# A change to a kernel

A Trainium2 kernel in raw Bass for eight cores. Each change is traced through the code before it is run; then its result is given, and at the end why.

## The inputs

From the reference program:

~~~python
D_MODEL = 2048
BATCH = 1
SEQ = 16384
DEPTH = 1
MIX_WIDTH = D_MODEL
A_HEAD_DIM = 128
A_WIDTH = MIX_WIDTH // 2
A_HEADS = A_WIDTH // A_HEAD_DIM
A_PATTERNS = ((128, 1), (512, 4), (2048, 16))
B_HEAD_DIM = 64
B_WIDTH = MIX_WIDTH - A_WIDTH
B_HEADS = B_WIDTH // B_HEAD_DIM
B_KV_HEADS = 2
B_GROUP = B_HEADS // B_KV_HEADS
B_KV_WIDTH = B_KV_HEADS * B_HEAD_DIM
B_WINDOW = 128
IN_WIDTH = 3 * A_WIDTH + B_WIDTH + 2 * B_KV_WIDTH
FF_MULTIPLE = 256
D_FF = ((8 * D_MODEL + 3 * FF_MULTIPLE - 1) // (3 * FF_MULTIPLE)) * FF_MULTIPLE
BLOCK = 128
ROPE_THETA = 10000.0
ALPHA = (2 * DEPTH) ** 0.25
BETA = (8 * DEPTH) ** -0.25
LN_EPS = 1e-5
RMS_EPS = 1e-6
kernel_name = "hymba_dilated_sinkswa_deepnorm_swiglu"
def setup_inputs(seed: int = 0) -> dict:
    key = jax.random.key(seed)
    ks = jax.random.split(key, 14)
    f32 = jnp.float32
    x = jax.random.normal(ks[0], (BATCH, SEQ, D_MODEL), f32)
    col_scale = jnp.asarray(np.concatenate([
        np.ones(2 * A_WIDTH, np.float32), np.full(A_WIDTH, BETA, np.float32),
        np.ones(B_WIDTH + B_KV_WIDTH, np.float32), np.full(B_KV_WIDTH, BETA, np.float32)]))
    w_in = jax.random.normal(ks[1], (DEPTH, D_MODEL, IN_WIDTH), f32) * (D_MODEL ** -0.5) * col_scale
    b_in = 0.02 * jax.random.normal(ks[2], (DEPTH, IN_WIDTH), f32)
    sinks = 0.5 * jax.random.normal(ks[3], (DEPTH, B_HEADS), f32)
    g_mix_a = 1.0 + 0.02 * jax.random.normal(ks[4], (DEPTH, A_WIDTH), f32)
    g_mix_b = 1.0 + 0.02 * jax.random.normal(ks[5], (DEPTH, B_WIDTH), f32)
    w_out = jax.random.normal(ks[6], (DEPTH, MIX_WIDTH, D_MODEL), f32) * (MIX_WIDTH ** -0.5) * BETA
    ln1_g = 1.0 + 0.02 * jax.random.normal(ks[7], (DEPTH, D_MODEL), f32)
    ln1_b = 0.02 * jax.random.normal(ks[8], (DEPTH, D_MODEL), f32)
    w_up = jax.random.normal(ks[9], (DEPTH, D_MODEL, 2 * D_FF), f32) * (D_MODEL ** -0.5) * BETA
    w_down = jax.random.normal(ks[10], (DEPTH, D_FF, D_MODEL), f32) * (D_FF ** -0.5) * BETA
    ln2_g = 1.0 + 0.02 * jax.random.normal(ks[11], (DEPTH, D_MODEL), f32)
    ln2_b = 0.02 * jax.random.normal(ks[12], (DEPTH, D_MODEL), f32)
    return {"x": x, "w_in": w_in, "b_in": b_in, "sinks": sinks, "g_mix_a": g_mix_a,
            "g_mix_b": g_mix_b, "w_out": w_out, "ln1_g": ln1_g, "ln1_b": ln1_b,
            "w_up": w_up, "w_down": w_down, "ln2_g": ln2_g, "ln2_b": ln2_b}
~~~

## The kernel

This version passes the check below. Parts that the changes do not touch are left out, as marked.

~~~python
import math
from contextlib import ExitStack
import numpy as np
import concourse.bass as bass
import concourse.mybir as mybir
from concourse.bass_utils import run_bass_kernel_spmd
F32 = mybir.dt.float32
BF16 = mybir.dt.bfloat16
AF = mybir.ActivationFunctionType
ALU = mybir.AluOpType
NCORES = 8
S = 16384
D = 2048
TOK = S // NCORES
KC = D // 128
# ... lines 16 to 20 left out
RMS_EPS = 1e-6
TS = 512
# ... lines 23 to 29 left out
    def wait_ge(self, sem, value):
        if value > self.passed.get(sem, 0):
            self.passed[sem] = value
            self.eng.wait_ge(sem, value)
# ... lines 34 to 42 left out
TILES = projection_tiles()
NO = {t: n for n, t in enumerate(TILES)}
TURNED = ("k0", "kh", "kb", "q", "k1")
# ... lines 46 to 52 left out
TURN_NO = running(TURNED)
ACT_NO = running(TURNED + ("vh", "vb"))
# ... lines 55 to 76 left out
LEAD, STEPS_B = 25, 64
ATT_B = [0] * 104
for si_ in range(STEPS_B):
    ATT_B[LEAD + (si_ + 1) * (95 - LEAD) // STEPS_B - 1] += 1
# ... lines 81 to 90 stand in the diff
SCALE_STEP = [int(6.0 + i * 8.5 / 16 + (0.2 if i < 8 else 0.4)) for i in range(16)]
CUT = KC - 3
TAIL = [(n, h) for n in range(CUT) for h in range(2)] + [(n, h) for h in range(2) for n in range(CUT, KC)]
LN1_STEP = [[int(2.1 + i * per) for i in range(16)] for per in (14 / 16, 14 / 16, 12 / 16)]
XS_STEP = [12, 12, 13, 14, 14, 14, 15, 15]
XS_DOWN = [17 + i // 2 for i in range(20)]
def build(debug=False):
# ... lines 98 to 114 left out
    gmix_d = dt("gmix", [128, KC], F32, kind="ExternalInput").ap()
# ... lines 116 to 124 left out
    with stack:
        ARENA_EL = 106400
        arena = stack.enter_context(nc.sbuf_tensor("arena", [128, ARENA_EL], BF16))
        PB = [stack.enter_context(nc.psum_tensor("pb%d" % i, [128, 512], F32)) for i in range(7)]
        PT = stack.enter_context(nc.psum_tensor("pt", [128, 1024], BF16))
        banks = [PB[i][:, :] for i in range(7)] + [PT[:, :].bitcast(F32)]
        def sem(name):
            return stack.enter_context(nc.semaphore(name))
        def sems(name, n):
            return [sem("%s%d" % (name, i)) for i in range(n)]
        def at(o, n, dty):
            nel = n * (2 if dty == F32 else 1)
            assert o + nel <= ARENA_EL, (o, nel)
            v = arena[:, o:o + nel]
            return v.bitcast(F32) if dty == F32 else v
# ... lines 140 to 147 left out
        IDENT, PERMA, PERMB, ONES = (cst[:, i * 128:(i + 1) * 128] for i in range(4))
        binb = take(NCH_IN, F32)
        gmix = take(KC, F32)
# ... lines 151 to 155 left out
        pre = ring(512, BF16, 2)
# ... lines 157 to 163 left out
        wsl = ring(KC * 128, BF16, 5)
        t1 = ring(512, F32, 2)
        t2 = take(512, F32)
# ... lines 167 to 175 left out
        vw_x3 = at(o_rb + 8192 + 3 * KC * 512, KC * 512, BF16)
        vw_w = at(o_w, KC * 512, BF16)
        spill_k = [at(o_rb + 8192 + 2 * KC * 512 + i * 512, 512, BF16) for i in range(16)]
        spill_v = [at(o_w + i * 512, 512, BF16) for i in range(12)]
        spill_o = [at(o_h + 4096 + i * 512, 512, BF16) for i in range(8)]
        halo_x = at(o_h, 4 * KC * 512, BF16).rearrange("p (t k c) -> p t k c", t=4, k=KC)
# ... lines 182 to 194 left out
        kT = ring(2 * TOK, BF16, 2)
        vblk = ring(69 * 128, BF16, 2)
        qr = ring(512, BF16, 3)
        p6 = take(6 * 512, BF16)
        pba = [p6[:, i * 512:(i + 1) * 512] for i in range(6)]
        lsb = ring(512, F32, 2)
        k1 = [take(17 * 128, BF16), at(o_bva, 17 * 128, BF16)]
        maskA = at(o_w + 2 * KC * 128, 12 * 512, BF16)
        qa = [at(h_base + i * 512, 512, BF16) for i in range(2)]
        psum = [[at(h_base + 1024 + (3 * i + j) * 512, 512, BF16) for j in range(3)] for i in range(2)]
        cur["o"] = h_base + FC * ROW
        o_xr = cur["o"]
        xr = ring(TS, F32, 4)
        o_r8 = cur["o"]
        sq = ring(TS, BF16, 2)
        zb = ring(TS, BF16, 2)
        rs = ring(TS, F32, 2)
        acc = [[at(o_r8 + (2 * h + i) * ROW, TS, F32) for i in range(2)] for h in range(2)]
        o_wk = cur["o"]
        wk = ring(TS, F32, 4)
# ... lines 215 to 221 stand in the diff
        tmp1 = at(o_ab, TS, F32)
        o_w2 = cur["o"]
        w2 = ring(FC * 128, BF16, 2) + [at(o_wk, FC * 128, BF16)]
        mc = [[at(o_w2 + FC * 128 + (2 * h + i) * ROW, TS, F32) for i in range(2)] for h in range(2)]
        o_x = cur["o"]
        xt = [ring(TS, BF16, KC) for t in range(2)]
        zr = ring(TS, F32, KC)
        zx = [at(o_x + i * ROW, TS, F32) for i in range(KC)]
        sq1 = take(TS, F32)
        za = zr + [at(h_base + i * ROW, TS, F32) for i in range(4)]
        hrow = [at(h_base + (f + 12) % FC * ROW, 2 * TS, BF16) for f in range(FC)]
        yt_o = (h_base + 4 * ROW, o_w2)
        yt = [[at(o + c * TS, TS, BF16) for c in range(KC)] for o in yt_o]
        wo = [at(h_base + (12 + 2 * n) * ROW, KC * 128, BF16) for n in range(KC)]
        wv = [at(h_base + (20 + 4 * i) * ROW, KC * 256, BF16) for i in range(2)]
        o_z = o_x + 2 * KC * TS
        a11, a12, a21, a22 = (at(o_x + i * 4096, 4096, BF16) for i in range(4))
        s1, s2, s5 = (at(o_z + i * ROW, 4096, BF16) for i in (12, 8, 4))
        s6, s7 = a21, a12
        u1, u6 = (at(o_sg + i * ROW, 1024, BF16) for i in range(2))
        u3, u4, u7 = (at(o_xr + i * ROW, 1024, BF16) for i in range(3))
        c22 = [at(o_r8 + i * ROW, TS, F32) for i in range(2)]
        m2s, c11 = (at(o_r8 + i * ROW, TS, F32) for i in (2, 3))
        g21 = xr[3]
        zrow = [at(h_base + i * ROW, TS, F32) for i in range(12)]
        w_in, xh_in, xo_in = sems("w_in", 9), [sems("xh_in%d_" % t, 2) for t in range(4)], sems("xo_in", 4)
        ropeA_in, ropeB_in = sems("ropeA_in", 4), sems("ropeB_in", 4)
        cst_in, binb_in, bva_in, small_in = sem("cst_in"), sem("binb_in"), sem("bva_in"), sem("small_in")
        vx3_in, vrb_in, vww_in = sem("vx3_in"), sem("vrb_in"), sem("vww_in")
        maskA_in, maskB_in = sem("maskA_in"), sem("maskB_in")
# ... lines 252 to 254 left out
        y_in, wo_in, xr_in = sems("y_in", 2), sems("wo_in", 4), sems("xr_in", 4)
        wk_out, wk_in, zd_out = sems("wk_out", 6), sems("wk_in", 4), sems("zd_out", 4)
        w2_in, wv_in, out_out = sems("w2_in", 3), sems("wv_in", 2), sem("out_out")
        acc_full, acc_act, acc_val = sem("acc_full"), sem("acc_act"), sem("acc_val")
        rot_full, rope_dve = sem("rot_full"), sem("rope_dve")
        vt_full, vt_copied, gmix_set, esink_set = sem("vt_full"), sem("vt_copied"), sem("gmix_set"), sem("esink_set")
        sb_full, sb_exp, sb_mask = sem("sb_full"), sem("sb_exp"), sem("sb_mask")
        ob_full, lb_sum, lb_inv, yb_set = sem("ob_full"), sem("lb_sum"), sem("lb_inv"), sem("yb_set")
        q_full, q_dve, k1_set = sem("q_full"), sem("q_dve"), sem("k1_set")
# ... lines 264 to 270 stand in the diff
        xs_dve, xs_pool, gate_set, h_set = (sem(n) for n in ("xs_dve", "xs_pool", "gate_set", "h_set"))
        dn_full, r_set, zz_set, zsq_set, acc_set = (sem(n) for n in ("dn_full", "r_set", "zz_set", "zsq_set", "acc_set"))
        cast_set, tot_full, ln2_dve, ln2_act, ln2_pool, mc_set = (
            sem(n) for n in ("cast_set", "tot_full", "ln2_dve", "ln2_act", "ln2_pool", "mc_set"))
        pe, act, dve, pool, sp = Prog(nc.tensor), Prog(nc.scalar), Prog(nc.vector), Prog(nc.gpsimd), Prog(nc.sync)
        scale_a, scale_b = 1.0 / math.sqrt(128.0), 1.0 / math.sqrt(64.0)
        def x_cols(half, tt, kc, lo, hi):
            if half == 0:
                return xh[tt][kc // 8][:, (kc % 8) * 512 + lo:(kc % 8) * 512 + hi]
            return xo[tt][:, kc * 512 + lo:kc * 512 + hi]
# ... lines 281 to 284 left out
        def like(ap, dst):
            return ap if len(dst.shape) == 2 else ap.rearrange("p (a b) -> p a b", a=dst.shape[1])
        def turned_to(n):
# ... lines 288 to 293 left out
                return kbh
            if kind == "kb":
                return by_block(kTB, b)
# ... lines 297 to 304 stand in the diff
            kt = kT[h % 2]
            own, halo, blk = kt[:, TOK:2 * TOK], kt[:, 0:TOK], k1[h % 2]
            p2 = lambda j: own[:, 512 * k + 128 * j:512 * k + 128 * j + 128] if j >= 0 else halo[:, 512 * k + 384:512 * k + 512]
# ... lines 308 to 319 left out
            segs = [(p1(b0 - 1), b0, 0, 32, ("c", 32 * b0))]
            segs += [(p1(b), b + 1, 32 + 64 * (b - b0), 64, ("c", 32 * b)) for b in range(b0, b0 + 7)]
            return segs + [(p1(b0 + 7), b0 + 8, 480, 32, ("c", 32 * (b0 + 7)))]
        def query_view(t, where, n):
            return by4(t)[:, where[1], :] if where[0] == "a" else t[:, where[1]:where[1] + n]
        def y0_of(r):
            return yt[0][r // 4] if r % 4 == 0 else yro[(r - r // 4 - 1) % 4]
        def pe_turn(n):
            r = TURN_NO[n] - 1
            w = 128 if TILES[n][0] == "kh" else 512
            perm = PERMA if TILES[n][0] in ("k0", "k1") else PERMB
            pe.wait_ge(cst_in, 16)
# ... lines 332 to 338 stand in the diff
            before = before_of(n)
            if n == 169:
                pe.wait_ge(q_dve, 3)
            elif before >= 0 and TILES[before][0] in VALUES:
                pe.wait_ge(acc_val, VAL_NO[before])
            elif before >= 0:
                pe.wait_ge(acc_act, ACT_NO[before])
            after_turn = n > 0 and n != 168 and TILES[n - 1][0] in TURNED
            if kind in VALUES:
# ... lines 348 to 355 left out
                for kc in range(KC):
                    ins = nc.tensor.matmul(pb, x_cols(half, tt, kc, s0, s0 + 128), w[:, kc * 512:(kc + 1) * 512],
                                           start=(kc == 0), stop=(kc == KC - 1))
                ins.then_inc(acc_full, 1)
            else:
                s, load = slot_of(kind, a)
                w = wsl[s]
                pe.wait_ge(w_in[s], 16 * load)
                for kc in range(KC):
                    if kind in ("kh", "vh"):
                        o, x = pb[:, 0:128].rearrange("p (a b) -> p a b", a=4), halo_x[:, :, kc, 480:512]
                    elif kind == "k0":
                        if kc % 8 == 0:
                            pe.wait_ge(xh_in[b][kc // 8], 16)
# ... lines 370 to 376 left out
                    ins = nc.tensor.matmul(o, w[:, kc * 128:(kc + 1) * 128], x, start=(kc == 0), stop=(kc == KC - 1))
                ins.then_inc(acc_full, 1)
            if after_turn:
                pe_turn(n - 1)
        def pe_tiles_together():
            for half in range(2):
                pe.wait_ge(xh_in[1][half], 16)
                for n in TOGETHER:
# ... lines 385 to 388 left out
                    for kc in range(8 * half, 8 * half + 8):
                        ins = nc.tensor.matmul(banks[bank_of(n)], wsl[s][:, kc * 128:(kc + 1) * 128],
# ... lines 391 to 397 left out
        def pe_turn_v():
            pe.wait_ge(acc_act, ACT_NO[NO["vb", 0, 3]])
            for i in range(3):
                if i:
                    pe.wait_ge(vt_copied, i)
                for j in range(min(8, 17 - 8 * i)):
                    b = 8 * i + j - 1
                    src = vbh if b < 0 else vTB[:, 128 * b:128 * b + 128]
                    ins = nc.tensor.transpose(PT[:, j * 128:(j + 1) * 128], src, IDENT)
                ins.then_inc(vt_full, 1)
        def pe_score_b(si):
# ... lines 409 to 411 left out
            pe.wait_ge(rope_dve, 3 * TURN_NO[NO["q", 4 * g + 3, 3]])
            pe.wait_ge(vt_copied, 3)
            for e in range(2):
                s = 2 * si + e
                lo, hi = 64 * e, 64 * e + 64
                kk = kbh[lo:hi, :] if kb < 0 else kTB[lo:hi, 128 * kb:128 * kb + 128]
                if s >= 3:
                    pe.wait_ge(sb_exp, s - 2)
                nc.tensor.matmul(sB[s % 3].rearrange("p (a w) -> p a w", w=32), kk, qv[lo:hi, :, 32 * qb:32 * qb + 32],
                                 start=True, stop=True).then_inc(sb_full, 1)
        def pe_value_b(si):
# ... lines 423 to 425 left out
            if prev and si >= 2:
                pe.wait_ge(lb_sum, si // 2)
# ... lines 428 to 432 left out
            for e in range(2):
                ins = nc.tensor.matmul(PB[6][64 * e:64 * e + 64, :], ONES[:, 0:64], pb4[(2 * si + e) % 4],
                                       start=prev, stop=not prev, skip_group_check=True)
            ins.then_inc(ob_full, 1)
        def pe_query(r, lo, hi):
            h, k = r // 4, r % 4
            s, load = slot_of("qa", h)
            if lo == 0:
                pe.wait_ge(w_in[s], 16 * load)
# ... lines 442 to 452 stand in the diff
        def pe_score_a(u):
            r, i = u // 6, u % 6
            h = r // 4
            pe.wait_ge(kT_in[h % 2], 16 * (h // 2 + 1))
            pe.wait_ge(q_dve, 4 * r + 4)
            if i in (2, 3):
# ... lines 459 to 474 stand in the diff
            r, i = u // 6, u % 6
            h = r // 4
            ob, p_ = OA[r % 2], pba[i]
# ... lines 478 to 481 left out
            elif i == 0 and r == 1:
                pe.wait_ge(acc_act, ACT_NO[169])
            elif i == 0:
                pe.wait_ge(ya_set, r - 1)
            segs = segments(u)
            v_ = vblk[h % 2]
            for j, (keys, vi, o, n, where) in enumerate(segs):
                ins = nc.tensor.matmul(query_view(ob, where, n), v_[:, vi * 128:(vi + 1) * 128], p_[:, o:o + n],
                                       start=(i == 0 and j == 0), stop=(i == 5 and j == len(segs) - 1), skip_group_check=True)
            ins.then_inc(pv_full, 1)
        def pe_sums_a(r):
            pe.wait_ge(ps_set, 3 * r + 3)
# ... lines 494 to 520 stand in the diff
        def stat_banks(i):
            return (banks[3], banks[4]) if i % 2 == 1 else (banks[5], banks[6])
        def pe_stats(k):
            t, n = k // KC, k % KC
            s0, s1 = stat_banks(t)
            pe.wait_ge(st_set, 2 * (k + 1))
            if n == 0 and t == 0:
                pe.wait_ge(la_inv, 64)
                pe.wait_ge(ya_set, 32)
            elif n == 0 and t == 1:
                pe.wait_ge(sa_exp, 192)
            elif n == 0:
                pe.wait_ge(ln1_dve, 32 * (t - 1))
            nc.tensor.matmul(s0, ONES, zb[k % 2], start=(n == 0), stop=(n == KC - 1))
            nc.tensor.matmul(s1, ONES, sq[k % 2], start=(n == 0), stop=(n == KC - 1)).then_inc(st_full, 1)
# ... lines 536 to 539 left out
        def up_block(g, b):
            p, f = g // FC, g % FC
            w = wv[f] if g < 2 else w2[f % 2]
            return w[:, b * 1024:(b + 1) * 1024]
# ... lines 544 to 556 stand in the diff
                ins = nc.tensor.matmul(banks[n % 3], wo[n][:, kc * 128:(kc + 1) * 128], yt[t % 2][kc],
                                       start=(begins and kc == lo), stop=(ends and kc == hi - 1))
            if ends:
                ins.then_inc(o_full, 1)
        def pe_up(g, j):
            ba, bb, bc, bd = banks[0], banks[1], banks[2], banks[7]
            pb, w, x = ((ba, u1, s1), (bb, up_block(g, 0), s2), (bc, up_block(g, 3), s5), (bd, u6, s6), (ba, u7, s7),
                        (bb, u4, a22), (bc, u3, a11))[j]
            p = g // FC
            if j == 0:
# ... lines 567 to 572 left out
                if f_of(g) == 0 and p == 0:
                    pe.wait_ge(z_set, 64)
                    pe.wait_ge(rt_set, 16)
# ... lines 576 to 596 left out
            for kc in range(8):
                ins = nc.tensor.matmul(pb, w[:, kc * 128:(kc + 1) * 128], x[:, kc * TS:(kc + 1) * TS],
# ... lines 599 to 608 left out
        def pe_down(p, i, n, h, lo, hi):
# ... lines 610 to 620 left out
            for fc in range(lo, hi):
                ins = nc.tensor.matmul(banks[i % 3], w[:, fc * 128:(fc + 1) * 128], hrow[fc][:, h * TS:(h + 1) * TS],
                                       start=(fc == 0), stop=(fc == FC - 1), skip_group_check=True)
            if hi == FC:
                ins.then_inc(dn_full, 1)
        def pe_program():
# ... lines 627 to 646 left out
            for u in range(200):
                r, i = u // 6, u % 6
                if u < 192:
# ... lines 650 to 657 left out
                        pe_value_a(u - 3)
                    if i == 3 and r:
                        pe_sums_a(r - 1)
                if u == 191:
                    for v in (189, 190, 191):
                        pe_value_a(v)
                for j in range(8):
                    if SQ_A[j] == u - 1:
                        pe_square_sum(0, 8 + j)
# ... lines 667 to 675 stand in the diff
                    if t == 0 and n < 3:
                        pe_out_part(t, n, 0, 8, False, True)
                    else:
                        pe_out_part(t, n, 0, KC, True, True)
# ... lines 680 to 705 left out
        def act_evict(n):
# ... lines 707 to 709 left out
            src = banks[bank_of(n)][:, 0:w]
            act.wait_ge(binb_in, 16)
            act.wait_ge(acc_full, n + 1)
            if kind in TURNED:
                r = TURN_NO[n] - 1
                dst = pre[r % 2][:, 0:w]
                if r >= 2:
                    act.wait_ge(rot_full, r - 1)
                    act.wait_ge(rope_dve, 3 * (r - 2) + 1)
            else:
                dst = vbh if kind == "vh" else by_block(vTB, b)
            nc.scalar.activation(out=dst, in_=like(src, dst), func=AF.Identity, bias=binb[:, ch:ch + 1],
                                 scale=1.0).then_inc(acc_act, 1)
        def act_exp_b(si):
            for e in range(2):
# ... lines 725 to 728 left out
                nc.scalar.activation(out=pb4[s % 4], in_=sB[s % 3], func=AF.Exp, scale=scale_b).then_inc(sb_exp, 1)
        def act_inverse_b(b):
            l_ = lsb4[b % 2]
            act.wait_ge(lb_sum, b + 1)
            nc.scalar.activation(out=l_, in_=l_, func=AF.Ln).then_inc(lb_inv, 1)
            act.wait_ge(lb_inv, 2 * b + 1)
            nc.scalar.activation(out=l_, in_=l_, func=AF.Exp, scale=-1.0).then_inc(lb_inv, 1)
        def act_exp_a(u):
            r, i = u // 6, u % 6
            act.wait_ge(sa_full, u + 1)
            if u < 6:
                act.wait_ge(ob_full, 64)
                act.wait_ge(yb_set, 32)
# ... lines 742 to 748 stand in the diff
                act.wait_ge(sa_full, 6 * (r - 2) + 4)
            nc.scalar.copy(out=qa[r % 2].rearrange("p (a m) -> p a m", a=4), in_=by4(qr[r % 3])).then_inc(qa_set, 1)
        def act_inverse_a(r):
            l_ = lsb[r % 2]
            act.wait_ge(l_full, r + 1)
            if r >= 2:
                act.wait_ge(ya_set, r - 1)
            nc.scalar.activation(out=l_, in_=LA, func=AF.Ln).then_inc(la_inv, 1)
            act.wait_ge(la_inv, 2 * r + 1)
            nc.scalar.activation(out=l_, in_=l_, func=AF.Exp, scale=-1.0).then_inc(la_inv, 1)
# ... lines 759 to 769 stand in the diff
            else:
                dst = rq[j % 2]
                act.wait_ge(y_in[t % 2], 16 if t == 1 else 16 * (t // 2 + 1))
                act.wait_ge(ss_full, 16 * t + j - 1)
            nc.scalar.activation(out=dst, in_=yt[t % 2][c], func=AF.Square).then_inc(sqa_set, 1)
        def act_root(t, g):
            e = 4 * t + 2 * (1 - g)
            act.wait_ge(ss_full, 16 * t + 8 * (2 - g))
            if t:
# ... lines 779 to 785 stand in the diff
        def act_stats(k):
            z = z_of(k // KC, k % KC)
            act.wait_ge(z_set, k + 1)
            if k < 2:
                act.wait_ge(ss_full, 16)
            else:
                act.wait_ge(st_full, k - 1)
            nc.scalar.copy(out=zb[k % 2], in_=z).then_inc(st_set, 1)
            nc.scalar.activation(out=sq[k % 2], in_=z, func=AF.Square).then_inc(st_set, 1)
        def act_finish(c, scratch):
# ... lines 796 to 799 left out
            nc.scalar.activation(out=vr, in_=vr, func=AF.Ln, bias=LN_EPS, scale=1.0).then_inc(fin_act, 1)
            act.wait_ge(fin_act, 3 * c + 2)
            nc.scalar.activation(out=vr, in_=vr, func=AF.Exp, scale=-0.5).then_inc(fin_act, 1)
# ... lines 803 to 807 left out
        def act_ln1(t, n):
            k, (s, use) = 16 * t + n, ln1_slot(t, n)
            act.wait_ge(ln1_dve, 2 * k + 2)
            if t < 2:
                nc.scalar.activation(out=xt[t][n], in_=wk2[s], func=AF.Identity, bias=lnp[:, 1, n:n + 1],
                                     scale=lnp[:, 0, n:n + 1]).then_inc(x_set, 1)
            nc.scalar.dma_start(out=x1s_d[n, :, t * TS:(t + 1) * TS], in_=wk2[s]).then_inc(wk_out[s], 16)
        def act_up_copy(g, i):
            src, dst = ((banks[0], c22[g % 2]), (banks[1], m2s), (banks[2], c11))[i]
            act.wait_ge(m_full, 7 * g + i + 1)
            if g == 0:
                act.wait_ge(st_full, 64)
                act.wait_ge(sc_set, 64)
# ... lines 821 to 828 left out
            nc.scalar.copy(out=dst, in_=src).then_inc(copy_set, 1)
# ... lines 830 to 839 left out
        def act_residual(j):
# ... lines 841 to 843 left out
            nc.scalar.activation(out=xr[k % 4], in_=xr[k % 4], func=AF.Identity, bias=lnp[:, 1, n:n + 1],
                                 scale=lnp[:, 0, n:n + 1]).then_inc(r_set, 1)
        def act_reload(j):
# ... lines 847 to 849 left out
            nc.scalar.activation(out=xt[t % 2][n], in_=wk[j % 4], func=AF.Identity, bias=lnp[:, 1, n:n + 1],
                                 scale=lnp[:, 0, n:n + 1]).then_inc(x_set, 1)
# ... lines 852 to 881 left out
        def act_ln2(m):
# ... lines 883 to 885 left out
            nc.scalar.activation(out=z, in_=z, func=AF.Identity, bias=lnp[:, 3, n:n + 1],
                                 scale=lnp[:, 2, n:n + 1]).then_inc(ln2_act, 1)
            act.wait_ge(ln2_act, m + 1)
            nc.scalar.dma_start(out=outT_d[n, :, t * TS:(t + 1) * TS], in_=z).then_inc(wk_out[m % 4], 16)
# ... lines 890 to 894 left out
        def act_tail(h, n):
# ... lines 896 to 900 left out
            nc.scalar.activation(out=z, in_=z, func=AF.Identity, bias=lnp[:, 3, n:n + 1],
                                 scale=lnp[:, 2, n:n + 1]).then_inc(ln2_act, 1)
        def act_program():
# ... lines 904 to 906 left out
            nc.scalar.activation(out=esink, in_=esink, func=AF.Exp).then_inc(esink_set, 1)
# ... lines 908 to 918 left out
            for u in range(200):
# ... lines 920 to 923 left out
                if u >= 6 and u % 6 == 4 and u < 192:
                    act_inverse_a(u // 6 - 1)
                if u % 6 == 5 and u < 186:
# ... lines 927 to 938 stand in the diff
                    act_root(0, 0)
            for t in range(NT):
                for n in range(KC):
# ... lines 942 to 963 left out
            for i in range(32):
# ... lines 965 to 967 left out
                nc.scalar.dma_start(out=z_d[n, :, h * TS:(h + 1) * TS], in_=zz_of(0, n, h)).then_inc(zd_out[i % 4], 16)
# ... lines 969 to 1000 left out
            for m in range(16):
                act_tail(1, m)
        def dve_turn(n):
# ... lines 1004 to 1010 stand in the diff
            elif kind in ("kb", "q"):
                tab = ropeB[b]
                dve.wait_ge(ropeB_in[b], 16)
# ... lines 1014 to 1016 left out
            if n >= 168:
                dve.wait_ge(q_dve, 4)
            dve.wait_ge(acc_act, ACT_NO[n])
            nc.vector.tensor_tensor(out=a_, in0=p_, in1=tab[:, 0:w], op=ALU.mult).then_inc(rope_dve, 1)
            dve.wait_ge(rot_full, r + 1)
            dve.wait_ge(rope_dve, 3 * r)
            nc.vector.tensor_tensor(out=b_, in0=q_, in1=tab[:, w:2 * w], op=ALU.mult).then_inc(rope_dve, 1)
# ... lines 1024 to 1029 left out
            dst = turned_to(n)
            dve.wait_ge(rope_dve, 3 * r + 2)
            nc.vector.tensor_tensor(out=dst, in0=like(a_, dst), in1=like(b_, dst), op=ALU.add).then_inc(rope_dve, 1)
        def dve_value(n):
            kind, g, m = TILES[n]
            c = 16 * g + m
            if kind == "v0":
                dst = spill_v[c % 12]
                dve.wait_ge(v0_out[c // 4 % 3], 64 * (c // 12))
            else:
                dst = spill_o[c % 8]
# ... lines 1041 to 1043 left out
            nc.vector.tensor_tensor(out=dst, in0=banks[bank_of(n)], in1=bva[:, g * 512:(g + 1) * 512],
                                    op=ALU.add).then_inc(acc_val, 1)
        def dve_mask_b(si):
# ... lines 1047 to 1049 left out
            for e in range(2):
                s = 2 * si + e
                dve.wait_ge(sb_exp, s + 1)
                nc.vector.tensor_tensor(out=pb4[s % 4], in0=pb4[s % 4], in1=maskB[:, mi * 512:(mi + 1) * 512],
                                        op=ALU.mult).then_inc(sb_mask, 1)
        def dve_sums_b(b):
# ... lines 1056 to 1059 left out
            nc.vector.tensor_tensor(out=l_.rearrange("p (j q) -> p j q", j=4), in0=PB[6][:].rearrange("p (j q) -> p j q", j=4),
                                    in1=sink, op=ALU.add).then_inc(lb_sum, 1)
        def dve_finish_b(b):
            g, qb, l_ = b // 16, b % 16, lsb4[b % 2]
            yv = q4[g].rearrange("p (a w) -> p a w", w=512)[:, :, 32 * qb:32 * qb + 32]
            dve.wait_ge(lb_inv, 2 * b + 2)
            nc.vector.tensor_tensor(out=yv, in0=PB[5][:].rearrange("p (a w) -> p a w", w=32),
                                    in1=l_.rearrange("p (a w) -> p a w", w=32), op=ALU.mult).then_inc(yb_set, 1)
# ... lines 1068 to 1074 stand in the diff
                dve.wait_ge(binb_in, 16)
                dve.wait_ge(q_full, r + 1)
                dve.wait_ge(q_dve, 4 * r)
                dve.wait_ge(rope_dve, 3 * TURN_NO[169 if r else 167])
                nc.vector.scalar_tensor_tensor(out=a_, in0=qb_, scalar=bias, in1=cs, op0=ALU.add,
                                               op1=ALU.mult).then_inc(q_dve, 1)
                nc.vector.scalar_tensor_tensor(out=b_[0:64, :], in0=qb_[64:128, :], scalar=bias[64:128], in1=sn[64:128, :],
                                               op0=ALU.add, op1=ALU.mult).then_inc(q_dve, 1)
            elif part == 1:
                nc.vector.scalar_tensor_tensor(out=b_[64:128, :], in0=qb_[0:64, :], scalar=bias[0:64], in1=sn[0:64, :],
                                               op0=ALU.add, op1=ALU.mult).then_inc(q_dve, 1)
            else:
                if r < 3:
                    dve.wait_ge(ob_full, 64)
                else:
                    dve.wait_ge(sa_full, 6 * (r - 2))
                dve.wait_ge(q_dve, 4 * r + 3)
                nc.vector.tensor_tensor(out=qr[r % 3], in0=a_, in1=b_, op=ALU.subtract).then_inc(q_dve, 1)
        def dve_turn_k(h, c):
            dve.wait_ge(kT_in[h % 2], 16 * (h // 2 + 1))
            if h < 2:
                dve.wait_ge(sb_full, 128)
            else:
                dve.wait_ge(sa_full, 24 * (h - 1))
            src = kT[h % 2]
            if c == 0:
                nc.vector.tensor_copy(out=k1[h % 2][:, 0:128].rearrange("p (c i) -> p c i", c=4),
                                      in_=src[:, 0:TOK].rearrange("p (c w) -> p c w", c=4)[:, :, 480:512]).then_inc(k1_set, 1)
            nc.vector.tensor_copy(out=k1[h % 2][:, 128:].rearrange("p (b c i) -> p c b i", b=16, c=4)[:, c, :, :],
                                  in_=src[:, TOK + 512 * c:TOK + 512 * c + 512].rearrange("p (b i) -> p b i",
                                                                                          b=16)).then_inc(k1_set, 1)
        def dve_mask_a(u):
# ... lines 1107 to 1109 left out
            dve.wait_ge(sa_exp, u + 1)
            nc.vector.tensor_tensor(out=pba[i], in0=pba[i], in1=maskA[:, mi * 512:(mi + 1) * 512],
                                    op=ALU.mult).then_inc(sa_mask, 1)
        def dve_product(r):
            c = r - r // 4 - 1
            if r % 4 and c >= 4:
# ... lines 1116 to 1131 stand in the diff
            dve.wait_ge(gmix_set, 1)
            dve.wait_ge(rt_set, 4 * t + 2 * (1 - g) + 2)
            nc.vector.scalar_tensor_tensor(out=yt[t % 2][c], in0=yt[t % 2][c], scalar=gmix[:, c:c + 1], in1=rs[g],
                                           op0=ALU.mult, op1=ALU.mult).then_inc(sc_set, 1)
        def dve_out(k):
            dve.wait_ge(xr_in[k % 4], 16 * (k // 4 + 1))
            dve.wait_ge(o_full, k + 1)
            nc.vector.scalar_tensor_tensor(out=z_of(k // KC, k % KC), in0=xr[k % 4], scalar=ALPHA, in1=banks[k % KC % 3], op0=ALU.mult,
                                           op1=ALU.add).then_inc(z_set, 1)
        def dve_finish(c, scratch):
# ... lines 1142 to 1146 left out
            nc.vector.tensor_scalar(out=mu, in0=mu, scalar1=1.0 / D, scalar2=None, op0=ALU.mult).then_inc(fin_dve, 1)
            dve.wait_ge(fin_act, 3 * c + 1)
            nc.vector.scalar_tensor_tensor(out=vr, in0=vr, scalar=1.0 / D, in1=scratch, op0=ALU.mult,
                                           op1=ALU.subtract).then_inc(fin_dve, 1)
        def dve_ln1(t, n):
# ... lines 1152 to 1154 left out
            if k < 6:
                dve.wait_ge(ss_full, 16)
# ... lines 1157 to 1160 left out
            nc.vector.tensor_tensor(out=wk2[s], in0=wk2[s], in1=vr, op=ALU.mult).then_inc(ln1_dve, 1)
        def dve_up(g, i):
# ... lines 1163 to 1169 left out
            elif i == 2:
                dve.wait_ge(comb_set, 6 * g + 2)
                dve.wait_ge(m_full, 7 * g + 4)
                nc.vector.tensor_tensor(out=t_, in0=t_, in1=banks[7], op=ALU.add).then_inc(comb_set, 1)
            elif i == 3:
                dve.wait_ge(m_full, 7 * g + 5)
                nc.vector.tensor_tensor(out=c11, in0=banks[0], in1=m2s, op=ALU.subtract).then_inc(comb_set, 1)
# ... lines 1177 to 1193 left out
        def dve_weights(g, i):
            b11, b12, b21, b22 = (up_block(g, b) for b in range(4))
            dst, x, y, op, product = ((u1, b11, b22, ALU.add, 1), (u6, b11, b12, ALU.add, 4), (u7, b21, b22, ALU.add, 5),
# ... lines 1197 to 1217 left out
        def dve_x_sum(p, i, q):
            dst, x, y, op = (v if e == 3 else v[:, q * 1024:(q + 1) * 1024] for e, v in enumerate(x_sum(i)))
# ... lines 1220 to 1270 left out
        def dve_tail(h, n):
# ... lines 1272 to 1278 left out
            nc.vector.tensor_tensor(out=z, in0=z, in1=vr, op=ALU.mult).then_inc(ln2_dve, 1)
        def dve_program():
            for n in range(HALO):
                if n and TILES[n - 1][0] in TURNED:
                    dve_turn(n - 1)
                if n == 48:
                    dve.wait_ge(small_in, 64)
                    nc.vector.tensor_scalar(out=gmix, in0=gmix, scalar1=32.0, scalar2=None, op0=ALU.mult).then_inc(gmix_set, 1)
# ... lines 1287 to 1309 left out
            for part in range(3):
                dve_query(0, part)
            for c in range(4):
                dve_turn_k(0, c)
            dve_turn(168)
            dve_turn(169)
            for u in range(200):
                r, i = u // 6, u % 6
# ... lines 1318 to 1336 stand in the diff
            for t in range(NT):
                for n in range(KC):
                    if t and n == 0:
# ... lines 1340 to 1418 left out
        def pool_y(t, lo, hi):
            dst = at(yt_o[t % 2] + lo * TS, (hi - lo) * TS, BF16).rearrange("p (c w) -> p c w", w=TS)
# ... lines 1421 to 1427 left out
        def pool_sums_a(r, j):
# ... lines 1429 to 1434 left out
            dst, two = psum[r % 2][(0, 2, 1)[j]], p6[:, 1024 * j:1024 * j + 1024]
            if j == 1:
                pair, dst = two.rearrange("p (t a m) -> p t a m", t=2, a=4), by4(dst)
            else:
                w = 128 if j == 0 else 32
                pair, dst = two.rearrange("p (n t w) -> p t n w", t=2, w=w), dst.rearrange("p (n w) -> p n w", w=w)
            nc.gpsimd.tensor_tensor(out=dst, in0=pair[:, 0, :, :], in1=pair[:, 1, :, :], op=ALU.add).then_inc(ps_set, 1)
        WK_ALL = [16 * c for c in (22, 22, 21, 21)]
        def pool_x_sums(i):
            dst, x, y, op = x_sum(i)
# ... lines 1445 to 1599 left out
        def sp_residual(k):
# ... lines 1601 to 1607 left out
            if k < 64:
                src = xres_d[k % KC, :, k // KC * TS:(k // KC + 1) * TS]
            else:
# ... lines 1611 to 1613 left out
                src = x1s_d[n, :, t * TS:(t + 1) * TS]
# ... lines 1615 to 1624 left out
        def sp_values(h):
            if h >= 2:
                sp.wait_ge(pv_full, 24 * (h - 1))
            v3, src, done = vblk[h % 2].rearrange("p (b d) -> p b d", d=128), vn_d[h], v_in[h % 2]
# ... lines 1629 to 1645 left out
        def sp_store_values(n):
# ... lines 1647 to 1649 left out
            src = spill_o[c % 8] if half else spill_v[c % 12]
# ... lines 1651 to 1760 left out
def _masks(core):
# ... lines 1762 to 1779 left out
    cb, pb = z(kn <= qn), z(kn > qn)
    mb = cat(*([cb] * 4 + [pb] * 4 + [off(pb)] * 4))
    return np.ascontiguousarray(ma), np.ascontiguousarray(mb)
def _consts():
    pa = np.zeros((128, 128), np.float32)
    pb = np.zeros((128, 128), np.float32)
# ... lines 1786 to 1789 left out
def prepare_inputs(x, w_in, b_in, sinks, g_mix_a, g_mix_b, w_out, ln1_g, ln1_b, w_up, w_down, ln2_g, ln2_b):
# ... lines 1791 to 1816 left out
    gmix = con(gm.reshape(KC, 128).T)
# ... lines 1818 to 1856 left out
~~~

## The check

Each version is built for the chip and then run in the instruction-level simulator with its race detector on. The run must end, and the outputs must be finite and agree with the reference within bounds. A version can fail by a data race, a semaphore race, a deadlock, NaN or inf, wrong values, a read of memory that it has not written, or a refusal by the build. The simulator fills memory that was never written with NaN and refuses most reads of bytes that still belong to an earlier tile.

## Change 1, to the kernel above

~~~diff
--- before.py
+++ after.py
@@ -81,10 +81,10 @@
 FIRST_B = [sum(ATT_B[:k]) for k in range(105)]
 def step_b(si):
     return si // 32, (si % 32) // 2, si % 2 == 0
-SQ_B = [162, 165, 168, 171, 177, 178, 179, 180]
-SQ_A = [184 + i // 2 for i in range(8)]
-SCALE_0 = [int(185.7 + i / 2) for i in range(16)]
-TOTALS_B, ROOT_B, ROOT_A = 183, 184, 188
+SQ_B = [172 + j for j in range(8)]
+SQ_A = [180 + j for j in range(8)]
+SCALE_0 = [182, 183, 184, 185, 186, 186, 187, 187] + [190 + i // 2 for i in range(8)]
+TOTALS_B, ROOT_B, ROOT_A = 180, 181, 189
 CH_ORDER = list(range(8, 16)) + list(range(8))
 SQ_STEP = {1: [1, 1, 2, 2, 3, 3, 4, 4], 0: [5, 5, 6, 6, 7, 7, 8, 8]}
 ROOT_STEP = {1: 5, 0: 9}
@@ -215,7 +215,6 @@
         o_sg = cur["o"]
         sg = ring(TS, F32, 2)
         wk2 = wk + sg
-        first_sq = [at(o_wk + i * TS, TS, BF16) for i in range(4)] + sq + zb
         o_ab = cur["o"]
         accb = ring(TS, BF16, 2)
         rq = accb
@@ -264,7 +263,7 @@
         sa_full, sa_exp, sa_mask, pv_full = sem("sa_full"), sem("sa_exp"), sem("sa_mask"), sem("pv_full")
         la_inv, ya_set = sem("la_inv"), sem("ya_set")
         qa_set, ps_set, l_full = sem("qa_set"), sem("ps_set"), sem("l_full")
-        sqa_set, sqd_set, ss_full, rt_set, sc_set = (sem(n) for n in ("sqa_set", "sqd_set", "ss_full", "rt_set", "sc_set"))
+        sqa_set, ss_full, rt_set, sc_set = (sem(n) for n in ("sqa_set", "ss_full", "rt_set", "sc_set"))
         o_full, z_set, st_set, st_full = (sem(n) for n in ("o_full", "z_set", "st_set", "st_full"))
         fin_dve, fin_act, ln1_dve, x_set = (sem(n) for n in ("fin_dve", "fin_act", "ln1_dve", "x_set"))
         m_full, copy_set, comb_set, us_set = (sem(n) for n in ("m_full", "copy_set", "comb_set", "us_set"))
@@ -297,8 +296,10 @@
             c0 = (a % 4) * TOK + b * 512
             return q4[a // 4][:, c0:c0 + 512]
         sB = [banks[3], banks[4], banks[7]]
-        sA = [banks[3], banks[4], banks[2], banks[7]]
+        sA, QA = [banks[3], banks[4], banks[7]], [banks[0], banks[2]]
         OA, LA = [banks[5], banks[1]], banks[6]
+        def turn_bank(n):
+            return banks[2] if n < 168 else banks[6]
         def segments(u):
             r, i = u // 6, u % 6
             h, k = r // 4, r % 4
@@ -332,7 +333,9 @@
             pe.wait_ge(acc_act, ACT_NO[n])
             if r >= 1:
                 pe.wait_ge(rope_dve, 3 * r - 1)
-            nc.tensor.matmul(banks[2][:, 0:w], perm, pre[r % 2][:, 0:w], start=True, stop=True).then_inc(rot_full, 1)
+            if n == 168:
+                pe.wait_ge(lb_sum, 32)
+            nc.tensor.matmul(turn_bank(n)[:, 0:w], perm, pre[r % 2][:, 0:w], start=True, stop=True).then_inc(rot_full, 1)
         def pe_tile(n):
             kind, a, b = TILES[n]
             pb = banks[bank_of(n)]
@@ -442,11 +445,13 @@
                 if r == 0:
                     pe.wait_ge(acc_act, ACT_NO[166])
                 elif r == 1:
-                    pe.wait_ge(acc_act, ACT_NO[169])
+                    pe.wait_ge(rope_dve, 3 * TURN_NO[167] - 1)
                 else:
-                    pe.wait_ge(q_dve, 4 * (r - 1) + 3)
+                    pe.wait_ge(q_dve, 4 * (r - 2) + 3)
+                    if r == 2:
+                        pe.wait_ge(acc_act, ACT_NO[169])
             for kc in range(lo, hi):
-                ins = nc.tensor.matmul(banks[0], wsl[s][:, kc * 128:(kc + 1) * 128], x_cols(1, k, kc, 0, 512),
+                ins = nc.tensor.matmul(QA[r % 2], wsl[s][:, kc * 128:(kc + 1) * 128], x_cols(1, k, kc, 0, 512),
                                        start=(kc == 0), stop=(kc == KC - 1))
             if hi == KC:
                 ins.then_inc(q_full, 1)
@@ -459,16 +464,14 @@
                 pe.wait_ge(qa_set, r + 1)
             if i >= 4:
                 pe.wait_ge(k1_set, 5 * (h + 1))
-            if u == 2:
-                pe.wait_ge(rope_dve, 3 * TURN_NO[169])
-            elif u < 4:
+            if u < 3:
                 pe.wait_ge(sb_exp, 128)
             else:
-                pe.wait_ge(sa_exp, u - 3)
+                pe.wait_ge(sa_exp, u - 2)
             segs = segments(u)
             for j, (keys, vi, o, n, where) in enumerate(segs):
                 q = qa[r % 2][:, 128 * where[1]:128 * where[1] + 128] if where[0] == "a" else query_view(qr[r % 3], where, n)
-                ins = nc.tensor.matmul(sA[u % 4][:, o:o + n], keys, q, start=(j == 0), stop=(j == len(segs) - 1),
+                ins = nc.tensor.matmul(sA[u % 3][:, o:o + n], keys, q, start=(j == 0), stop=(j == len(segs) - 1),
                                        skip_group_check=True)
             ins.then_inc(sa_full, 1)
         def pe_value_a(u):
@@ -494,27 +497,22 @@
             if r:
                 pe.wait_ge(la_inv, 2 * (r - 1) + 1)
             else:
-                pe.wait_ge(lb_sum, 32)
+                pe.wait_ge(rope_dve, 3 * TURN_NO[169])
             for j in range(3):
                 ins = nc.tensor.matmul(LA, ONES, psum[r % 2][j], start=(j == 0), stop=(j == 2))
             ins.then_inc(l_full, 1)
         def pe_square_sum(t, j):
-            pb = banks[0] if t == 0 else banks[7]
-            if t == 0 and j % 2:
-                pe.wait_ge(sqd_set, j // 2 + 1)
-            elif t == 0:
-                pe.wait_ge(sqa_set, j // 2 + 1)
-            else:
-                pe.wait_ge(sqa_set, 8 + 16 * (t - 1) + j + 1)
-            if j == 8:
+            pb = QA[j // 8] if t == 0 else banks[7]
+            pe.wait_ge(sqa_set, 16 * t + j + 1)
+            if t == 0 and j % 8 == 0:
+                pe.wait_ge(q_dve, 4 * (30 + j // 8) + 3)
+            elif j == 8:
                 pe.wait_ge(rt_set, 4 * t + 1)
-            elif j == 0 and t == 0:
-                pe.wait_ge(q_dve, 4 * 31 + 3)
             elif j == 0 and t == 1:
                 pe.wait_ge(sa_exp, 192)
             elif j == 0:
                 pe.wait_ge(rt_set, 4 * (t - 1) + 3)
-            src = first_sq[j % 8] if t == 0 else rq[j % 2]
+            src = kT[0][:, 512 * (j % 8):512 * (j % 8) + 512] if t == 0 else rq[j % 2]
             nc.tensor.matmul(pb, ONES, src, start=(j % 8 == 0), stop=(j % 8 == 7)).then_inc(ss_full, 1)
         def f_of(g):
             return g % FC
@@ -544,13 +542,13 @@
         def pe_out_part(t, n, lo, hi, begins, ends):
             k = 16 * t + n
             pe.wait_ge(wo_in[n // 4], 64)
-            pe.wait_ge(sc_set, 16 * t + (8 if lo == 8 else 16))
+            pe.wait_ge(sc_set, 16 * t + (8 if lo >= 8 else 16))
             if begins and k == 0:
-                pe.wait_ge(rt_set, 4)
+                pe.wait_ge(rt_set, 1)
             elif begins and k == 1:
                 pe.wait_ge(ya_set, 32)
             elif begins and k == 2:
-                pe.wait_ge(sa_exp, 192)
+                pe.wait_ge(rt_set, 3)
             elif begins:
                 pe.wait_ge(z_set, k - 2 if n else k)
             for kc in range(lo, hi):
@@ -667,9 +665,10 @@
                 if u == TOTALS_B:
                     for j in range(8):
                         pe_square_sum(0, j)
+                if u in (189, 190):
+                    pe_out_part(0, 0, 8 + 4 * (u - 189), 12 + 4 * (u - 189), u == 189, False)
+            pe_sums_a(31)
             pe_out_part(0, 2, 8, KC, True, False)
-            pe_out_part(0, 0, 8, KC, True, False)
-            pe_sums_a(31)
             pe_out_part(0, 1, 8, KC, True, False)
             for t in range(NT):
                 for n in range(KC):
@@ -742,7 +741,7 @@
             else:
                 act.wait_ge(pv_full, u - 5)
                 act.wait_ge(ps_set, 3 * (r - 1) + i // 2 + 1)
-            nc.scalar.activation(out=pba[i], in_=sA[u % 4], func=AF.Exp, scale=scale_a).then_inc(sa_exp, 1)
+            nc.scalar.activation(out=pba[i], in_=sA[u % 3], func=AF.Exp, scale=scale_a).then_inc(sa_exp, 1)
         def act_query_a(r):
             act.wait_ge(q_dve, 4 * r + 4)
             if r >= 2:
@@ -759,11 +758,11 @@
         def act_square(t, j):
             c = CH_ORDER[j]
             if t == 0:
-                dst = first_sq[j % 8]
+                dst = kT[0][:, 512 * (j % 8):512 * (j % 8) + 512]
                 if j < 8:
                     act.wait_ge(y_in[0], 16)
-                    act.wait_ge(q_full, 28)
-                    act.wait_ge(q_dve, 4 * 31 if j >= 4 else 4 * 28)
+                    act.wait_ge(sa_full, 168)
+                    act.wait_ge(k1_set, 35)
                 else:
                     act.wait_ge(ya_set, 4 * c + 1)
                     act.wait_ge(ss_full, j - 7)
@@ -779,7 +778,7 @@
                 act.wait_ge(sc_set, 16 * (t - 1) + 8 * (2 - g))
             else:
                 act.wait_ge(q_dve, 128)
-            nc.scalar.activation(out=rs[g], in_=banks[0] if t == 0 else banks[7], func=AF.Ln, bias=1024.0 * RMS_EPS,
+            nc.scalar.activation(out=rs[g], in_=QA[1 - g] if t == 0 else banks[7], func=AF.Ln, bias=1024.0 * RMS_EPS,
                                  scale=1.0).then_inc(rt_set, 1)
             act.wait_ge(rt_set, e + 1)
             nc.scalar.activation(out=rs[g], in_=rs[g], func=AF.Exp, scale=-0.5).then_inc(rt_set, 1)
@@ -927,12 +926,12 @@
                     act_query_a(u // 6 + 1)
                 if u == 195:
                     act_inverse_a(31)
-                for j in range(0, 8, 2):
+                for j in range(8):
                     if SQ_B[j] == u:
                         act_square(0, j)
                 if u == ROOT_B:
                     act_root(0, 1)
-                for j in range(0, 8, 2):
+                for j in range(8):
                     if SQ_A[j] == u:
                         act_square(0, 8 + j)
                 if u == ROOT_A:
@@ -1004,7 +1003,7 @@
             kind, a, b = TILES[n]
             r = TURN_NO[n] - 1
             w = 128 if kind == "kh" else 512
-            a_, b_, p_, q_ = t1[r % 2][:, 0:w], t2[:, 0:w], pre[r % 2][:, 0:w], banks[2][:, 0:w]
+            a_, b_, p_, q_ = t1[r % 2][:, 0:w], t2[:, 0:w], pre[r % 2][:, 0:w], turn_bank(n)[:, 0:w]
             if kind == "kh":
                 tab = ropeBh
                 dve.wait_ge(small_in, 64)
@@ -1068,7 +1067,7 @@
         def dve_query(r, part):
             h, k = r // 4, r % 4
             cs, sn = ropeA[k][:, 0:512], ropeA[k][:, 512:1024]
-            a_, b_, qb_ = t1[r % 2], t2, banks[0]
+            a_, b_, qb_ = t1[r % 2], t2, QA[r % 2]
             bias = binb[:, h:h + 1]
             if part == 0:
                 dve.wait_ge(ropeA_in[k], 32)
@@ -1116,16 +1115,6 @@
                 dve.wait_ge(yro_out[c % 4], 16 * (c // 4))
             dve.wait_ge(la_inv, 2 * r + 2)
             nc.vector.tensor_tensor(out=y0_of(r), in0=OA[r % 2], in1=lsb[r % 2], op=ALU.mult).then_inc(ya_set, 1)
-        def dve_square(j):
-            c = CH_ORDER[j]
-            if j < 8:
-                dve.wait_ge(y_in[0], 16)
-                dve.wait_ge(q_full, 28)
-                dve.wait_ge(q_dve, 4 * 31 if j >= 4 else 4 * 28)
-            else:
-                dve.wait_ge(ya_set, 4 * c + 1)
-                dve.wait_ge(ss_full, j - 7)
-            nc.vector.tensor_tensor(out=first_sq[j % 8], in0=yt[0][c], in1=yt[0][c], op=ALU.mult).then_inc(sqd_set, 1)
         def dve_scale(t, i):
             c = CH_ORDER[i]
             g = c // 8
@@ -1318,19 +1307,14 @@
                 h, k = r // 4, r % 4
                 if u < 192:
                     dve_mask_a(u)
-                    if k >= 2 and i in (0, 1) and h + 1 < 8:
-                        dve_turn_k(h + 1, 2 * (k - 2) + i)
-                    if i in (1, 2, 3) and r + 1 < 32:
-                        dve_query(r + 1, i - 1)
+                    if k >= 2 and i in (0, 2) and h + 1 < 8:
+                        dve_turn_k(h + 1, 2 * (k - 2) + i // 2)
+                    if i in (1, 3, 4) and r + 1 < 32:
+                        dve_query(r + 1, (0, 0, 0, 1, 2)[i])
                     if i == 5 and r:
                         dve_product(r - 1)
                 if u == 195:
                     dve_product(31)
-                for j in range(1, 8, 2):
-                    if SQ_B[j] == u:
-                        dve_square(j)
-                    if SQ_A[j] == u:
-                        dve_square(8 + j)
                 for j in range(16):
                     if SCALE_0[j] == u:
                         dve_scale(0, j)
~~~

### Trace

1. Hunks in order.
   - Tables: `SQ_B`, `SQ_A`, `SCALE_0`, `TOTALS_B`, `ROOT_B`, `ROOT_A` get new steps.
   - `first_sq` goes (it lay over `wk`, `sq`, `zb`).
   - `sqd_set` goes.
   - `sA` shrinks to banks 3, 4, 7. `QA` is banks 0, 2. `turn_bank` sends turns 168 and 169 to bank 6.
   - `pe_turn`: a wait on `lb_sum` 32 at n = 168.
   - `pe_query`: bank `QA[r % 2]`, waits two rows back.
   - `pe_score_a`: three banks, `sa_exp` u-2.
   - `pe_sums_a(0)`: waits `rope_dve` in place of `lb_sum`.
   - `pe_square_sum`: banks `QA[j // 8]`, sources in `kT[0]`, all counts on `sqa_set`.
   - `pe_out_part`: waits `rt_set` 1 and 3. Tile 0's second half moves to u = 189 and 190.
   - ACT: exp bank, squares into `kT[0]`, root bank, all 16 squares.
   - DVE: `dve_turn` and `dve_query` banks, `dve_square` gone. Key turns move to i = 0, 2, query parts to i = 1, 3, 4.

2. Turns in bank 6. Is bank 6 free for turn 168? Its last group-B reader is `dve_sums_b`, counted by `lb_sum`, and the new wait asks for 32. Could that wait hang? `pe_tile(169)` first waits `q_dve` 3, and on the DVE `dve_query(0, ...)` comes after everything in the left-out lines 1287 to 1309. No later printed DVE code calls `dve_sums_b`, so those sums precede it. Turn 169 waits `rope_dve` 3r-1, which is turn 168's read of bank 6. `pe_sums_a(0)` waits `3 * TURN_NO[169]`, so the turns are read before LA is written. Closed.

3. Query banks. Query 0 is in bank 0 after `ACT_NO[166]`. Query 1 is in bank 2 after `3 * TURN_NO[167] - 1`, the second multiply of turn 167 and the last reader of bank 2. Query 2 is in bank 0 after `q_dve` 3 (query 0's three reads) and `ACT_NO[169]`. Query 31 is in bank 2 after 4·29+3 = 119. Each query adds four to `q_dve`: two in part 0, one in part 1, one in part 2. The counts fit.

4. Scores. u = 0, 1, 2 wait `sb_exp` 128, which frees banks 3, 4, 7. u = 3 waits `sa_exp` 1, exp(0) having read `sA[0]`. u = 191 waits 189, that is exp(188), and 188 % 3 = 191 % 3 = 2. Sound.

5. Squares in `kT[0]`. The ring slot is 2·2048 = 4096 elements, and 8·512 = 4096 fits. Who else reads it? Head 6 is the last even head, rows 24 to 27, and `sa_full` 168 covers those scores. `k1_set` 35 = 5·7 covers the key turns through head 6. The second round waits `ss_full` j-7, so slot j-8 has been read. Whether some SP load lands on these bytes early stands in left-out lines and cannot be settled here.

6. Counts on `sqa_set`. At t = 0 ACT adds 16, and PE waits 1 to 16. At t = 1, j = 0, PE waits 17. These agree with ACT now doing all squares.

7. First square total at PE step 180. `pe_square_sum(0, 0)` waits `sqa_set` 1 and `q_dve` 4·30+3 = 123. Query 30 is worked by the DVE in row 29: part 0 at u = 175, part 1 at u = 177. The mask at 177 needs score 177, already issued by PE at step 180. ACT's squares 0 to 7 come at steps 172 to 179. This passes.

8. Second square group. `SQ_A[0]` is 180 and PE tests `SQ_A[j] == u - 1`, so PE calls `pe_square_sum(0, 8)` at u = 181. There `if t == 0 and j % 8 == 0: pe.wait_ge(q_dve, 4 * (30 + j // 8) + 3)` gives 4·31+3 = 127. Could an earlier wait already have passed 127? Scores in row 30 wait only 4·30+4 = 124. The wait is real.

9. Where does `q_dve` reach 127? After query 30 it is 124. `dve_query(31, ...)` runs when r + 1 = 31, so in row 30, u = 180 to 185. The new placement `if i in (1, 3, 4)` puts part 0 at u = 181 (125, 126), part 1 at u = 183 (127) and part 2 at u = 184 (128).

10. What must the DVE pass before part 1 at u = 183? The loop runs `dve_mask_a(u)` first at each u < 192, and that function has `dve.wait_ge(sa_exp, u + 1)`. At u = 182 it asks for 183, at u = 183 for 184. ACT's exp(182) waits `act.wait_ge(sa_full, u + 1)`, which is 183, and exp(183) waits 184. So scores 182 and 183 must have completed on TensorE.

11. Has PE issued them? The PE loop's value lag, `pe_value_a(u - 3)`, and the clean-up of 189, 190, 191 at u = 191 show score u belonging to step u. The call itself is in left-out lines 650 to 657. PE at step 181 stands at the wait for 127 and cannot reach steps 182 and 183. The wait sits in PE's own instruction stream; the Trainium skill's architecture page says each engine has its own stream and synchronizes only through semaphores, so nothing behind it is issued. The cycle is PE wait (`q_dve` 127) → DVE part 1 at 183 → mask 182 → exp 182 → score 182 → PE.

12. Can the cycle be escaped? One way is `dve_mask_a` skipping i = 2 and 3. Its first three lines are left out, but `maskA` has 12 slots of 512, which fits a mask for every i, and the wait printed is unconditional. The other way is scores issued two steps ahead, which the lag in step 11 speaks against. The old tables agree: part 1 stood at i = 2, u = 182, and the wait for 127 came at PE step 183, after score 182. The change moved part 1 one step later and the wait two steps earlier. The suspicion does not close.

13. Remaining places. `act_root(0, 1)` reads bank 0 after `ss_full` 8; out tile 0 enters bank 0 after `rt_set` 1, the Ln that reads it. Out tile 2 enters bank 2 after `rt_set` 3. Key turns at i = 0, 2 for k = 2, 3 give c = 0, 1, 2, 3, all before the next head. Query part 2 at i = 4 precedes ACT's `act_query_a(r + 1)` at i = 5. `pe_out_part` at u = 189 needs `sc_set` 8, given by DVE steps 182 to 187, but PE never gets there.

14. Weighing. Bank hand-overs and square counts are ordered. The possible overlay of `kT[0]` by an unseen load is only an unknown. The wait for `q_dve` 127 at PE step 181 depends on DVE work that itself needs scores 182 and 183, and does so on every schedule. The forecast is that TensorE, VectorE and ScalarE stop in row 30 and the run ends in a deadlock.

Verdict before the run: it deadlocks (chance of passing: 5 in 100).

### Result

The version deadlocked.

~~~text
DeadlockException: Deadlock detected!
simulate(): machine quiescent with 5 timeline(s) still parked — deadlock:
  Core 0: DVE waits for ACT, ACT waits for DVE.
  Core 0: DVE is stuck at I-23417 (EventSemaphore, just before kernel.py:1110): sa_exp (Sem207) is 182 and must be >= 183. ACT I-19195 (Activation, kernel.py:744) would add 1, but comes 8 instructions after I-19187, where ACT is stuck; 9 more instructions would add to it.
  Core 0: ACT is stuck at I-19187 (EventSemaphore, just before kernel.py:781): q_dve (Sem204) is 126 and must be >= 128. DVE I-23424 (TensorScalarPtr, kernel.py:1083) would add 1, but comes 7 instructions after I-23417, where DVE is stuck; 1 more instruction would add to it.
  Core 0: PL is stuck at I-27208 (EventSemaphore, just before kernel.py:1425): sa_mask (Sem208) is 182 and must be >= 184. DVE I-23418 (TensorTensor, kernel.py:1110) would add 1, but comes 1 instruction after I-23417, where DVE is stuck; 9 more instructions would add to it.
  Core 0: SP is stuck at I-28072 (EventSemaphore, just before kernel.py:1726): ya_set (Sem211) is 29 and must be >= 30. DVE I-23436 (TensorTensor, kernel.py:1117) would add 1, but comes 19 instructions after I-23417, where DVE is stuck; 2 more instructions would add to it.
  Core 0: PE is stuck at I-6907 (EventSemaphore, just before kernel.py:516): q_dve (Sem204) is 126 and must be >= 127. DVE I-23424 (TensorScalarPtr, kernel.py:1083) would add 1, but comes 7 instructions after I-23417, where DVE is stuck; 1 more instruction would add to it.
~~~

## Trying a fix

Steps 8 to 12 found PE's half, `q_dve` 126 against 127. The message adds ACT's own wait: `act_root(0, 1)` at `ROOT_B` 181 asks for `q_dve` 128. Parts 1 and 2 of query 31 now stand at u = 183 and 184, behind masks needing `sa_exp` 184 and 185. ACT stops with 182 counted, exp(182) behind the root. Mending PE alone would leave this cycle. A repair needs `ROOT_B` at 184 or later, after exp(184), and the second square group's first sum at PE step 183 or later. The scales of channels 8 to 15 need `rt_set` 2, so on DVE they must follow part 2. Retiming the tables keeps banks and waits intact: squares from 183, two per step, and first scales at 185 to 188.

~~~diff
--- before.py
+++ after.py
@@ -83,7 +83,7 @@
     return si // 32, (si % 32) // 2, si % 2 == 0
 SQ_B = [172 + j for j in range(8)]
-SQ_A = [180 + j for j in range(8)]
-SCALE_0 = [182, 183, 184, 185, 186, 186, 187, 187] + [190 + i // 2 for i in range(8)]
-TOTALS_B, ROOT_B, ROOT_A = 180, 181, 189
+SQ_A = [183 + j // 2 for j in range(8)]
+SCALE_0 = [185 + i // 2 for i in range(4)] + [187 + i // 2 for i in range(4)] + [190 + i // 2 for i in range(8)]
+TOTALS_B, ROOT_B, ROOT_A = 180, 184, 189
 CH_ORDER = list(range(8, 16)) + list(range(8))
 SQ_STEP = {1: [1, 1, 2, 2, 3, 3, 4, 4], 0: [5, 5, 6, 6, 7, 7, 8, 8]}
~~~

At PE step 184 score 183 is already issued, so `q_dve` 127 can come; at ACT step 184 exp(184) is done, so 128 can come. The last square sum is at PE step 187, before `ROOT_A`, and eight scales end at 188, before PE needs `sc_set` 8 at 189. The remaining risk is in left-out lines: `wo_in` may arrive too late for step 189, or a load may lie over `kT[0]`. Neither was reached before. Chance of passing: 62 in 100.

The patched version passed the check.

The run confirms that the retimed tables pass; no chip ran them. They cure both waits, adding none, and they also put the DVE's first scales behind part 2. Given up: the root returns from 181 to 184, the second group's first sum moves from PE step 181 to 184, and the first eight scales move from steps 182 to 187 to steps 185 to 188. "A repair needs `ROOT_B` at 184 or later" holds only while part 2 and the 128 wait stay. "Neither was reached before" is false for `kT[0]`: ACT had passed `ss_full` 8.

## Why change 1 failed

The deciding rule: a wait on an in-order stream must not stand before anything that its own producer needs. ACT's 128 wait was unchanged, and the order of the tables had protected it. In the kernel before the change `ROOT_B` was 184 and part 2 came at u = 183, so masks up to 183 needed only exps that ACT had already passed. The Trainium skill's architecture page has engines synchronize only through semaphores, so a chip would hang as well (not run).

The trace in hindsight. The trace predicted the hang through a different cycle from the one named: step 11 closes it through PE and score 182, while the message pairs DVE with ACT. The miss is in step 13, which follows `act_root(0, 1)` only to "after `ss_full` 8" and leaves out its wait on `q_dve` 128. Step 13 is also wrong that DVE steps 182 to 187 give `sc_set` 8: the scale at 182 waits for `rt_set` 2, which needs that root and so part 2, issued by the DVE only at 184. That third cycle was not reached, since the DVE was held at mask 182. Steps 8, 9 and 10 hold. Steps 11 and 12 rest on the left-out score call, and the message does not show `sa_full`. Step 12's doubt about a skipped mask is settled: `sa_mask` is 182 and the DVE is held at mask 182. The patched version has neither wait ahead of what its producer needs, since it moves PE's sum and ACT's root to step 184. Steps 2 and 5 lean on left-out lines.

To carry over. When a schedule table moves a block to an earlier step, or moves the producer of a count it waits for to a later one, list every wait inside the block, unchanged ones included, on each engine it runs on, and check that the producer's step needs nothing that engine issues later.
